# Filler matmuls on the tensor engine around the modulation, layer-start and routing waits

A Trainium2 kernel in raw Bass, reviewed for correctness before it was run.

## The reference

~~~python
import jax, jax.numpy as jnp
from jax import lax
import numpy as np
D_MODEL = 1024
BATCH = 1
SEQ = 128
DEPTH = 2
DEC_BATCH = 1
DEC_SEQ = 256
PAST_LEN = 128
GRID_W = 64
N_Q_HEADS = 8
N_KV_HEADS = 2
GQA_GROUP = N_Q_HEADS // N_KV_HEADS
HEAD_DIM = 64
AXIS_DIM = HEAD_DIM // 2
ATTN_WIDTH = N_Q_HEADS * HEAD_DIM
KV_WIDTH = N_KV_HEADS * HEAD_DIM
ROPE_THETA = 10000.0
Q_BLOCK = 128
HGRN_HEADS = 4
HGRN_K = 128
HGRN_V = 128
HGRN_WIDTH = HGRN_HEADS * HGRN_K
HGRN_CHUNK = 64
N_EXPERTS = 16
N_GROUPS = 4
EXPERTS_PER_GROUP = N_EXPERTS // N_GROUPS
TOP_K = 2
D_FF = 512
EPS = 1e-6
IN_WIDTHS = (ATTN_WIDTH, KV_WIDTH, KV_WIDTH, HGRN_WIDTH, HGRN_WIDTH, HGRN_WIDTH, HGRN_WIDTH, HGRN_WIDTH, D_MODEL, D_MODEL)
IN_COLS = ATTN_WIDTH + 2 * KV_WIDTH + 5 * HGRN_WIDTH + 2 * D_MODEL
kernel_name = 'hybrid_gqa_hgrn2_moe_diffusion_step'
F32 = jnp.float32
def split_points():
    pts, acc = [], 0
    for w in IN_WIDTHS[:-1]:
        acc += w
        pts.append(acc)
    return pts
def rms_norm(x, w):
    xf = x.astype(F32)
    y = xf * lax.rsqrt(jnp.mean(xf * xf, axis=-1, keepdims=True) + EPS)
    return (y * w.astype(F32)).astype(x.dtype)
def modulation(silu_cond, w_mod_l, b_mod_l):
    m = silu_cond @ w_mod_l + b_mod_l
    return jnp.split(m[:, None, :], 6, axis=-1)
def modulate(x, w, shift, scale):
    return rms_norm(x, w) * (1 + scale) + shift
def axial_rope_tables(n_tokens):
    rows = n_tokens // GRID_W
    row_ids = jnp.repeat(jnp.arange(rows), GRID_W).astype(F32)
    col_ids = jnp.tile(jnp.arange(GRID_W), rows).astype(F32)
    inv_freq = ROPE_THETA ** (-jnp.arange(0, AXIS_DIM, 2, dtype=F32) / AXIS_DIM)
    ang_r = row_ids[:, None] * inv_freq[None, :]
    ang_c = col_ids[:, None] * inv_freq[None, :]
    ang = jnp.concatenate([ang_r, ang_r, ang_c, ang_c], axis=-1)
    return jnp.cos(ang), jnp.sin(ang)
def apply_axial_rope(x, cos, sin):
    quarter = AXIS_DIM // 2
    def rot_half(u):
        return jnp.concatenate([-u[..., quarter:], u[..., :quarter]], axis=-1)
    rotated = jnp.concatenate([rot_half(x[..., :AXIS_DIM]), rot_half(x[..., AXIS_DIM:])], axis=-1)
    return (x.astype(F32) * cos + rotated.astype(F32) * sin).astype(x.dtype)
def block_attention(q, k, v):
    b, hkv, g, t, hd = q.shape
    nb = t // Q_BLOCK
    qb = q.reshape(b, hkv, g, nb, Q_BLOCK, hd).transpose(3, 0, 1, 2, 4, 5)
    kf, vf = k.astype(F32), v.astype(F32)
    scale = hd ** -0.5
    def one_block(qblk):
        s = jnp.einsum('bhgqd,bhkd->bhgqk', qblk.astype(F32), kf) * scale
        p = jax.nn.softmax(s, axis=-1)
        return jnp.einsum('bhgqk,bhkd->bhgqd', p, vf).astype(q.dtype)
    out = lax.map(one_block, qb)
    return out.transpose(1, 2, 3, 0, 4, 5).reshape(b, hkv * g, t, hd)
def hgrn_chunk_scan(q, k, v, log_f, s0):
    b, h, t, _ = q.shape
    dv = v.shape[-1]
    nc = t // HGRN_CHUNK
    def to_chunks(a):
        return a.reshape(b, h, nc, HGRN_CHUNK, a.shape[-1]).transpose(2, 0, 1, 3, 4).astype(F32)
    incl = jnp.tril(jnp.ones((HGRN_CHUNK, HGRN_CHUNK), dtype=bool))[:, :, None]
    def step(state, blk):
        qc, kc, vc, gc = blk
        bcum = jnp.cumsum(gc, axis=2)
        o_inter = jnp.einsum('bhck,bhkv->bhcv', qc * jnp.exp(bcum), state)
        diff = bcum[:, :, :, None, :] - bcum[:, :, None, :, :]
        decay = jnp.exp(jnp.where(incl, diff, -jnp.inf))
        scores = jnp.einsum('bhtk,bhsk,bhtsk->bhts', qc, kc, decay)
        o_intra = jnp.einsum('bhts,bhsv->bhtv', scores, vc)
        b_last = bcum[:, :, -1:, :]
        k_dec = kc * jnp.exp(b_last - bcum)
        new_state = jnp.exp(b_last[:, :, 0, :])[..., None] * state + jnp.einsum('bhsk,bhsv->bhkv', k_dec, vc)
        return new_state, o_inter + o_intra
    s_final, o = lax.scan(step, s0.astype(F32), (to_chunks(q), to_chunks(k), to_chunks(v), to_chunks(log_f)))
    return o.transpose(1, 2, 0, 3, 4).reshape(b, h, t, dv), s_final
def layer_lower_bounds(lb_logits):
    p = jax.nn.softmax(lb_logits.astype(F32), axis=0)
    return jnp.cumsum(p, axis=0) - p[0:1]
def hgrn_branch(h_q, h_ff, h_fb, h_i, h_g, lb_f, lb_b, hnorm_w, s0_f, s0_b):
    b, t, _ = h_q.shape
    def heads(a, d):
        return a.reshape(b, t, HGRN_HEADS, d).transpose(0, 2, 1, 3)
    q = heads(jax.nn.silu(h_q.astype(F32)), HGRN_K) * (HGRN_K ** -0.5)
    v = heads(h_i.astype(F32), HGRN_V)
    def gates(hf, lb):
        f = lb + (1.0 - lb) * jax.nn.sigmoid(hf.astype(F32))
        return heads(1.0 - f, HGRN_K), heads(jnp.log(f), HGRN_K)
    k_f, lf_f = gates(h_ff, lb_f)
    k_b, lf_b = gates(h_fb, lb_b)
    o_f, s_f = hgrn_chunk_scan(q, k_f, v, lf_f, s0_f)
    def flip(a):
        return jnp.flip(a, axis=2)
    o_b, s_b = hgrn_chunk_scan(flip(q), flip(k_b), flip(v), flip(lf_b), s0_b)
    o = o_f + flip(o_b)
    o = rms_norm(o, hnorm_w) * jax.nn.silu(heads(h_g.astype(F32), HGRN_V))
    o = o.transpose(0, 2, 1, 3).reshape(b, t, HGRN_WIDTH).astype(h_q.dtype)
    return o, s_f, s_b
def token_mixer(h, lw, rope, ctx):
    b, t, _ = h.shape
    a_q, a_k, a_v, h_q, h_ff, h_fb, h_i, h_g, g_attn, g_hgrn = jnp.split(h @ lw['w_in'], split_points(), axis=-1)
    q = rms_norm(a_q.reshape(b, t, N_Q_HEADS, HEAD_DIM), lw['q_norm']).transpose(0, 2, 1, 3)
    k = rms_norm(a_k.reshape(b, t, N_KV_HEADS, HEAD_DIM), lw['k_norm']).transpose(0, 2, 1, 3)
    v = a_v.reshape(b, t, N_KV_HEADS, HEAD_DIM).transpose(0, 2, 1, 3)
    if ctx is None:
        keys, vals = k, v
        s0_f = jnp.zeros((b, HGRN_HEADS, HGRN_K, HGRN_V), F32)
        s0_b = jnp.zeros((b, HGRN_HEADS, HGRN_K, HGRN_V), F32)
    else:
        ctx_k, ctx_v, s0_f, s0_b = ctx
        cos, sin = rope
        q = apply_axial_rope(q, cos, sin)
        k = apply_axial_rope(k, cos, sin)
        keys = jnp.concatenate([k, ctx_k.astype(k.dtype)], axis=2)
        vals = jnp.concatenate([v, ctx_v.astype(v.dtype)], axis=2)
    attn = block_attention(q.reshape(b, N_KV_HEADS, GQA_GROUP, t, HEAD_DIM), keys, vals)
    attn = attn.transpose(0, 2, 1, 3).reshape(b, t, ATTN_WIDTH)
    rec, s_f, s_b = hgrn_branch(h_q, h_ff, h_fb, h_i, h_g, lw['lb_f'], lw['lb_b'], lw['hnorm'], s0_f, s0_b)
    merged = (jax.nn.sigmoid(g_attn) * (attn @ lw['w_br_attn'])
              + jax.nn.sigmoid(g_hgrn) * (rec @ lw['w_br_hgrn']))
    return merged @ lw['w_out'], (k, v, s_f, s_b)
def moe_ffn(h, lw):
    b, t, d = h.shape
    xt = h.reshape(b * t, d)
    scores = jax.nn.sigmoid((xt @ lw['w_router']).astype(F32))
    sel = scores + lw['b_router'].astype(F32)
    grp_score = lax.top_k(sel.reshape(-1, N_GROUPS, EXPERTS_PER_GROUP), TOP_K)[0].sum(-1)
    best = jnp.argmax(grp_score, axis=-1)
    in_group = (jnp.arange(N_EXPERTS) // EXPERTS_PER_GROUP)[None, :] == best[:, None]
    _, idx = lax.top_k(jnp.where(in_group, sel, -jnp.inf), TOP_K)
    w = jnp.take_along_axis(scores, idx, axis=-1)
    w = w / jnp.sum(w, axis=-1, keepdims=True)
    gates = jnp.sum(jax.nn.one_hot(idx, N_EXPERTS, dtype=F32) * w[..., None], axis=1)
    act = jax.nn.silu(jnp.einsum('nd,edf->nef', xt, lw['w_gate'])) * jnp.einsum('nd,edf->nef', xt, lw['w_up'])
    y = jnp.einsum('nef,efd->nd', act * gates[..., None].astype(act.dtype), lw['w_down'])
    return y.reshape(b, t, d)
def run_layer(x, silu_cond, lw, rope, ctx):
    sh1, sc1, g1, sh2, sc2, g2 = modulation(silu_cond, lw['w_mod'], lw['b_mod'])
    out, ctx_tensors = token_mixer(modulate(x, lw['norm1'], sh1, sc1), lw, rope, ctx)
    x = x + g1 * out
    x = x + g2 * moe_ffn(modulate(x, lw['norm2'], sh2, sc2), lw)
    return x, ctx_tensors
def setup_inputs(seed: int = 0) -> dict:
    key = jax.random.key(seed)
    ks = jax.random.split(key, 32)
    def nrm(k, shape, scale=1.0):
        return jax.random.normal(k, shape, F32) * scale
    return {
        'x_prompt': nrm(ks[0], (BATCH, SEQ, D_MODEL)),
        'x_sample': nrm(ks[1], (DEC_BATCH, DEC_SEQ, D_MODEL)),
        'cache_k': nrm(ks[2], (DEC_BATCH, DEPTH, N_KV_HEADS, PAST_LEN, HEAD_DIM)),
        'cache_v': nrm(ks[3], (DEC_BATCH, DEPTH, N_KV_HEADS, PAST_LEN, HEAD_DIM)),
        'state_fwd': nrm(ks[4], (DEC_BATCH, DEPTH, HGRN_HEADS, HGRN_K, HGRN_V), 0.5),
        'state_bwd': nrm(ks[5], (DEC_BATCH, DEPTH, HGRN_HEADS, HGRN_K, HGRN_V), 0.5),
        'c': nrm(ks[6], (DEC_BATCH, D_MODEL)),
        'c_ctx': nrm(ks[7], (D_MODEL,)),
        'norm1_w': 1.0 + nrm(ks[8], (DEPTH, D_MODEL), 0.02),
        'norm2_w': 1.0 + nrm(ks[9], (DEPTH, D_MODEL), 0.02),
        'w_mod': nrm(ks[10], (DEPTH, D_MODEL, 6 * D_MODEL), 0.5 * D_MODEL ** -0.5),
        'b_mod': nrm(ks[11], (DEPTH, 6 * D_MODEL), 0.02),
        'w_in': nrm(ks[12], (DEPTH, D_MODEL, IN_COLS), D_MODEL ** -0.5),
        'q_norm_w': 1.0 + nrm(ks[13], (DEPTH, HEAD_DIM), 0.02),
        'k_norm_w': 1.0 + nrm(ks[14], (DEPTH, HEAD_DIM), 0.02),
        'hgrn_lb_fwd': 1.0 + nrm(ks[15], (DEPTH, HGRN_WIDTH), 0.1),
        'hgrn_lb_bwd': 1.0 + nrm(ks[16], (DEPTH, HGRN_WIDTH), 0.1),
        'hgrn_norm_w': 1.0 + nrm(ks[17], (DEPTH, HGRN_V), 0.02),
        'w_br_attn': nrm(ks[18], (DEPTH, ATTN_WIDTH, D_MODEL), ATTN_WIDTH ** -0.5),
        'w_br_hgrn': nrm(ks[19], (DEPTH, HGRN_WIDTH, D_MODEL), HGRN_WIDTH ** -0.5),
        'w_out': nrm(ks[20], (DEPTH, D_MODEL, D_MODEL), D_MODEL ** -0.5),
        'w_router': nrm(ks[21], (D_MODEL, N_EXPERTS), D_MODEL ** -0.5),
        'b_router': nrm(ks[22], (N_EXPERTS,), 0.01),
        'w_exp_gate': nrm(ks[23], (DEPTH, N_EXPERTS, D_MODEL, D_FF), D_MODEL ** -0.5),
        'w_exp_up': nrm(ks[24], (DEPTH, N_EXPERTS, D_MODEL, D_FF), D_MODEL ** -0.5),
        'w_exp_down': nrm(ks[25], (DEPTH, N_EXPERTS, D_FF, D_MODEL), D_FF ** -0.5),
    }
def reference(x_prompt, x_sample, cache_k, cache_v, state_fwd, state_bwd, c, c_ctx,
              norm1_w, norm2_w, w_mod, b_mod, w_in, q_norm_w, k_norm_w, hgrn_lb_fwd, hgrn_lb_bwd,
              hgrn_norm_w, w_br_attn, w_br_hgrn, w_out, w_router, b_router,
              w_exp_gate, w_exp_up, w_exp_down):
    lb_f_all = layer_lower_bounds(hgrn_lb_fwd)
    lb_b_all = layer_lower_bounds(hgrn_lb_bwd)
    def layer_weights(l):
        return {'norm1': norm1_w[l], 'norm2': norm2_w[l], 'w_mod': w_mod[l], 'b_mod': b_mod[l],
                'w_in': w_in[l], 'q_norm': q_norm_w[l], 'k_norm': k_norm_w[l],
                'lb_f': lb_f_all[l], 'lb_b': lb_b_all[l], 'hnorm': hgrn_norm_w[l],
                'w_br_attn': w_br_attn[l], 'w_br_hgrn': w_br_hgrn[l], 'w_out': w_out[l],
                'w_router': w_router, 'b_router': b_router,
                'w_gate': w_exp_gate[l], 'w_up': w_exp_up[l], 'w_down': w_exp_down[l]}
    silu_ctx = jax.nn.silu(c_ctx)[None, :]
    xp = x_prompt
    ks_out, vs_out, sf_out, sb_out = [], [], [], []
    for l in range(DEPTH):
        xp, (kc, vc, sf, sb) = run_layer(xp, silu_ctx, layer_weights(l), None, None)
        ks_out.append(kc)
        vs_out.append(vc)
        sf_out.append(sf)
        sb_out.append(sb)
    new_cache_k = jnp.stack(ks_out, axis=1)
    new_cache_v = jnp.stack(vs_out, axis=1)
    new_state_fwd = jnp.stack(sf_out, axis=1)
    new_state_bwd = jnp.stack(sb_out, axis=1)
    rope = axial_rope_tables(x_sample.shape[1])
    silu_c = jax.nn.silu(c)
    xs = x_sample
    for l in range(DEPTH):
        ctx = (cache_k[:, l], cache_v[:, l], state_fwd[:, l], state_bwd[:, l])
        xs, _ = run_layer(xs, silu_c, layer_weights(l), rope, ctx)
    return (xp, xs, new_cache_k, new_cache_v, new_state_fwd, new_state_bwd)
_drawn_inputs = setup_inputs
def setup_inputs(seed=0):
    import zlib
    import numpy as np
    out = dict(_drawn_inputs(seed))
    spreads = {}
    factors = {'cache_k': 3.142,
     'state_fwd': 8.0,
     'state_bwd': 8.0,
     'norm1_w': 2.798,
     'q_norm_w': 8.0,
     'k_norm_w': 2.86,
     'hgrn_norm_w': 4.239}
    for name, (base, spread) in spreads.items():
        noise = np.random.default_rng([zlib.crc32(name.encode()), seed]).standard_normal(out[name].shape)
        drawn = base * np.exp(spread * noise) if base else spread * noise
        out[name] = __import__('jax').numpy.asarray(drawn.astype(out[name].dtype))
    for name, factor in factors.items():
        out[name] = (out[name] * factor).astype(out[name].dtype)
    return out
~~~

## The kernel before

This version passed the check below.

Parts that the change does not touch are left out, as marked.

~~~python
from contextlib import ExitStack
import numpy as np
import concourse.bass as bass
from concourse import mybir
F32 = mybir.dt.float32
I32 = mybir.dt.int32
U8 = mybir.dt.uint8
ALU = mybir.AluOpType
ACT = mybir.ActivationFunctionType
AX = mybir.AxisListType
P = 128
D = 1024
KC = D // P
NT = 3
TOK = NT * P
DEPTH = 2
NQ, NKV, HD = 8, 2, 64
HH, HK = 4, 128
SEG = HH * NT
NE, NG, EPG = 16, 4, 4
FF = 512
BLK = 64
EPS = 1e-6
GRID_W = 64
ROPE_THETA = 10000.0
MAX_EXTRA = 12
YROWS = (NE + MAX_EXTRA) * BLK
XROWS = YROWS + BLK
FAR = 10000.0
NLOAD = NE - 2
MODS = 12
MOD_FIRST = 4
MOD_BEHIND = {"hq": 4, "fb": 6}
MOD_LEV = 8
COL_MODS = [0, 1, 2, 3, 12, 13, 14, 15]
ROW_MODS = [m for m in range(DEPTH * MODS) if m not in COL_MODS]
# ... lines 37 to 45 left out
MIX_UNITS = [mix_units(L) for L in range(DEPTH)]
MIX_SLOTS = 4
NU = [len(u) for u in MIX_UNITS]
UNIT_NO = [{u: n for n, u in enumerate(units)} for units in MIX_UNITS]
LAST_GROUP = {"q": NT - 1, "kv": NT - 1, "hq": HH - 1, "ff": HH - 1, "fb": HH - 1, "i": NT - 1, "g": NT - 1,
# ... lines 51 to 75 left out
GROUPS = [groups(L) for L in range(DEPTH)]
ALL_GROUPS = [(L, g) for L in range(DEPTH) for g in GROUPS[L]]
GROUP_NO = {lg: n for n, lg in enumerate(ALL_GROUPS)}
# ... lines 79 to 85 left out
UNIT_SLOT = [unit_slots(L)[0] for L in range(DEPTH)]
SLOT_LOADS = [[UNIT_SLOT[L].count(s) for s in range(9)] for L in range(DEPTH)]
EXPERT_LOADS = [8] * 3 + [7] * 3 + [1] * 3
FIRST_EXPERTS = [sorted(range(MIX_SLOTS), key=lambda s: unit_slots(L)[1][s]) + [4, 5] for L in range(DEPTH)]
def held_before(L, n):
    return max(i for i in range(n) if UNIT_SLOT[L][i] == UNIT_SLOT[L][n])
ATT_STEPS = 4 * NT
ATT_AT = {g: k for k, g in enumerate([("hq", 3)] + [("ff", h) for h in range(HH)] + [("fb", h) for h in range(HH)]
                                     + [("i", t) for t in range(NT)] + [("g", 0), ("g", 1)])}
NLEV = 7
LEV_STEPS = NLEV + 1
LEV_TILES = LEV_STEPS * NT
O_BANK = (6, 7, 2)
SMALL_LOADS = 16 * 9
# ... lines 100 to 103 left out
NCONST = 784
def shape_constants():
# ... lines 106 to 120 left out
    sign = np.tile(np.repeat([-1.0, 1.0], 16), 2).astype(np.float32)
# ... lines 122 to 131 left out
def build(nc, a, o):
    y_prompt, y_sample, new_k, new_v, new_sf, new_sb = o
    mod_scr = nc.dram_tensor("mod_scr", [DEPTH, 2, 6 * D], F32, kind="Internal").ap()
    y_scr = nc.dram_tensor("y_scr", [YROWS, D], F32, kind="Internal").ap()
    x_scr = nc.dram_tensor("x_scr", [XROWS, D], F32, kind="Internal").ap()
    with ExitStack() as ctx:
        def sb(name, shape, dt=F32):
            return ctx.enter_context(nc.sbuf_tensor(name, shape, dt))
        def sem(name):
            return ctx.enter_context(nc.semaphore(name))
# ... lines 142 to 149 left out
        gen = hT_gen[:, KC * TOK:KC * TOK + 9240]
        const = sb("const", [P, NCONST])
        masks = sb("masks", [P, LEV_STEPS, P], U8)
        prow = sb("prow", [48, P])
# ... lines 154 to 171 left out
        nov = sb("nov", [1, NE], I32)
        ident = const[:, C_ID:C_ID + P]
        tri = const[:, C_TRI:C_TRI + P]
        ones = const[:, C_ONE:C_ONE + P]
        iota = const[:, C_IOTA:C_IOTA + BLK]
        S = ring[:, 4:6, :].rearrange("p a b -> p (a b)")
        Q = S[:, 0:1536].rearrange("p (t c) -> p t c", t=NT)
# ... lines 179 to 184 left out
        PT = S[:, 7168:7936].rearrange("p (u k) -> p u k", u=2)
        AT = S[:, 1536:3072].rearrange("p (s t) -> p s t", s=SEG)
        E = [S[:, 3072:4608], S[:, 4608:6144]]
        orow = E[1].rearrange("p (t c) -> p t c", t=NT)
        MB = modb[:, 0:2].rearrange("p a b c -> p (a b c)")
        attnT = MB[:, 0:1536].rearrange("p (r t) -> p r t", r=4)
        W = [S[:, 6144:7680], MB[:, 1536:3072]]
        LR = (E, W)
# ... lines 193 to 234 left out
        pG = [ctx.enter_context(nc.psum_tensor(f"pG{i}", [P, 512], F32)) for i in range(2)]
        pS = ctx.enter_context(nc.psum_tensor("pS", [P, 2, 512], F32))
        pX = [ctx.enter_context(nc.psum_tensor(f"pX{i}", [P, 512], F32)) for i in range(4)]
# ... lines 238 to 364 left out
        EVAC = {
# ... lines 366 to 388 left out
        def _(sp):
# ... lines 390 to 394 left out
            sp.dma_start(prow[32:48, :], a["norm1_w"].rearrange("l (k c) -> (l k) c", k=KC)).then_inc(setup_in, 16)
            sp.dma_start(const[:, :], a["consts"]).then_inc(setup_in, 16)
            ov = sp.alloc_register("sp_further")
            sp.reg_mov(ov, 0)
# ... lines 399 to 429 left out
            for L in range(DEPTH):
# ... lines 431 to 480 left out
                def behind(p, c0, c):
                    n, e, s0 = p * 2 + c0, p * 2 + c, 3 * ((c + 1) % 2)
                    sp.wait_ge(e_gate, p * 2 + (L * NE + c0 + 1))
                    further_done(n, gate_and_up=True)
                    expert(L, e, s0, 0)
                    sp.wait_ge(e_up, p * 2 + (L * NE + c0 + 1))
# ... lines 487 to 506 left out
        def _(pool):
# ... lines 508 to 525 left out
            for L in range(DEPTH):
# ... lines 527 to 545 left out
                for n in range(2 * NT):
# ... lines 547 to 556 left out
                    if t > 0:
                        link(last)
                        cos = const[:, C_COS + HD * (t - 1):C_COS + HD * t]
                        sin = const[:, C_SIN + HD * (t - 1):C_SIN + HD * t].rearrange("p (a b c) -> p a b c", a=2, b=2)
                        A = scratch[:, 0:HD * heads].rearrange("p (h d) -> p h d", h=heads)
                        B = scratch[:, 512:512 + HD * heads].rearrange("p (h d) -> p h d", h=heads)
# ... lines 563 to 626 left out
        def _(act):
# ... lines 628 to 720 left out
            for L in range(DEPTH):
# ... lines 722 to 821 left out
                act.reg_mov(further_l, 0)
                def expert_of(p, c, load=True):
                    n = p * 2 + (L * NE + c)
                    b = c % 2
# ... lines 826 to 872 left out
        def _(dve):
# ... lines 874 to 1028 left out
            for L in range(DEPTH):
# ... lines 1030 to 1193 left out
                def ranks(out, x, n):
# ... lines 1195 to 1198 left out
                    b4 = cmp2[:, 0:16 * n].rearrange("p (n j i) -> p n j i", j=4, i=4)
                    before = const[:, C_BEFORE:C_BEFORE + 16]
                    dve.tensor_tensor(a4, xi, xj, ALU.is_gt)
                    link(dve.tensor_tensor(b4, xi, xj, ALU.is_equal))
# ... lines 1203 to 1228 left out
                dve.wait_ge(rt_pos, L + 1)
                link(dve.tensor_tensor(posm, t3(bank[4][:, 0:NT * NE]), t3(t48), ALU.add))
                dve.tensor_copy(pos, bank[4][:, 0:NT * NE])
                dve.tensor_copy(cnt, bank[4][:, NT * NE:NT * NE + NE])
                link(dve.tensor_tensor(Pm[:, :, :, :], iota.unsqueeze(1).unsqueeze(1).broadcast_to([P, NT, 2, BLK]),
                                       posm[:, :, 0:2].unsqueeze(3).broadcast_to([P, NT, 2, BLK]),
                                       ALU.is_equal))
                dve.sem_inc(e_P, 1)
                link(dve.tensor_scalar(novf, cnt, float(BLK), None, ALU.is_gt))
                for b in range(2, TOK // BLK):
                    link(dve.scalar_tensor_tensor(novf, cnt, float(BLK * b), novf, ALU.is_gt, ALU.add))
                dve.tensor_copy(nov[:, :], novf[0:1, :])
                link(dve.tensor_tensor_scan(ovs, ones[:, 0:NE], novf, 0.0, ALU.mult, ALU.add))
                link(dve.tensor_tensor(ovs, ovs, novf, ALU.subtract))
                link(dve.scalar_tensor_tensor(ob, ovs, float(BLK), const[:, C_OB:C_OB + NE], ALU.mult, ALU.add))
                link(dve.scalar_tensor_tensor(t3(idxa), t3(pos), float(BLK), bc(ob, [P, NT, NE], 1),
                                              ALU.is_ge, ALU.mult))
                link(dve.tensor_tensor(idxa, idxa, pos, ALU.add))
                link(dve.tensor_tensor(t3(idxa), t3(idxa), bc(const[:, C_E64:C_E64 + NE], [P, NT, NE], 1), ALU.add))
                for c, oh in enumerate((oh0, oh1)):
                    link(dve.tensor_tensor(t48, idxa, oh, ALU.mult))
                    link(dve.tensor_reduce(idxf[:, NT * c:NT * (c + 1)], t3(t48), AX.X, ALU.add))
                dve.tensor_copy(idx[:, :, :].rearrange("p c t -> p (c t)"), idxf).then_inc(route_ready, 1)
                dve.wait_ge(route_ready, L + 1)
                def expert_of(p, c, turned=True):
                    n = p * 2 + (L * NE + c)
                    dve.wait_ge(e_up, n + 1)
                    dve.wait_ge(e_silu, n + 2)
                    dve.tensor_tensor(by_pairs(actb), pairs(bank[3][:, 0:256]), pairs(gsil),
                                      ALU.mult).then_inc(e_act, 1)
                    dve.wait_ge(e_aTp, n + 1)
                    dve.tensor_copy(aT_dst(aT), aT_src(5)).then_inc(e_aT, 1)
                    if turned:
                        dve.wait_ge(e_xTp, p * 2 + (NLOAD * L + c))
                        dve.tensor_copy(xT_view(xT[1 - c % 2]), xT_src(4)).then_inc(e_xT, 1)
                    more = dve.value_load(nov[0:1, bass.ds(p * 2 + c, 1)], min_val=0, max_val=5)
                    with dve.If(more > 0):
                        with dve.Fori(0, more):
                            b = dve.snap(further)
                            dve.wait_ge(v_pe, b * 4 + 4)
                            dve.tensor_copy(xT_view(xT_o), xT_src(7)).then_inc(v_dve, 1)
                            dve.wait_ge(v_pe, b * 4 + 5)
                            dve.wait_ge(v_act, b + 1)
                            dve.tensor_tensor(by_pairs(act_o), pairs(bank[7][:, 0:256]), pairs(gsil_o),
                                              ALU.mult).then_inc(v_dve, 1)
                            dve.wait_ge(v_pe, b * 4 + 6)
                            dve.tensor_copy(aT_dst(aT_o), aT_src(6)).then_inc(v_dve, 1)
                            dve.wait_ge(v_pe, b * 4 + 7)
                            dve.wait_ge(v_dma, b * 32 + Y0)
                            dve.tensor_copy(y_o, bank[7]).then_inc(v_dve, 1)
                            dve.reg_add(further, further, 1)
                for c in range(3):
                    expert_of(0, c, c > 0)
                with dve.Fori(0, 6) as p:
                    expert_of(p, 3)
                    expert_of(p, 4)
                expert_of(6, 3, False)
            dve.wait_ge(gate_in, 16 * 4 * DEPTH)
            for t in range(NT):
                combine(DEPTH - 1, t, 0)
                combine(DEPTH - 1, t, 1)
        @block.tensor
        def _(pe):
            def transpose(out, in_, n=P):
                return pe.transpose(out, in_, ident[0:n, 0:n])
            def unit_in(L, name):
                s, n = landed_n(L, name)
                pe.wait_ge(landed[s], n)
                if name[0] in ("wba", "wbh"):
                    return ring[:, s, :].rearrange("p (k n) -> p k n", k=4)
                return ring[:, s, :].rearrange("p (k n) -> p k n", k=KC)
            def bank_read(n):
                L, (kind, i) = ALL_GROUPS[n]
                s, count = EVAC[kind](L, i)
                pe.wait_ge(s, count)
            def start_group(L, name):
                n = gno(L, name)
                if n >= 2:
                    bank_read(n - 2)
                return bank[n % 2]
            def finish_group(ins):
                ins.then_inc(group, 1)
            def mod(L, m):
                w = unit_in(L, ("mod", m))
                ps = start_group(L, ("mod", m))
                if m == 0:
                    pe.wait_ge(layer_in, 16 * DEPTH)
                for k in range(KC // 4):
                    for q in range(4):
                        pe.matmul(ps[32 * q:32 * q + 32, :], cst[:, 2 * q + k, :, :].rearrange("p c r -> p (c r)"),
                                  w[:, 2 * q + k, :], start=(k == 0), stop=False)
                for q in range(4):
                    r = 4 * (m % MODS) + q
                    ins = pe.matmul(ps[32 * q:32 * q + 32, P * q:P * (q + 1)], ident[:, r:r + 1].broadcast_to([P, 32]),
                                    brow[:, m // MODS, :], start=False, stop=True)
                finish_group(ins)
            def mod_sum(L, m):
                ps = start_group(L, ("ms", m))
                pe.wait_ge(mod_evac, m + 1)
                r = 32 * (m % 2)
                finish_group(pe.matmul(ps[r:r + 32, :], const[:, C_SEL:C_SEL + 32], mod_parts(m),
                                       start=True, stop=True))
            def mods_behind(L, kind):
                if L == 0 and kind in MOD_BEHIND:
                    m = MOD_BEHIND[kind]
                    mod(L, m)
                    mod(L, m + 1)
                    mod_sum(L, m)
                    mod_sum(L, m + 1)
            def mod_cols(L, m):
                ps = start_group(L, ("mc", m))
                pe.wait_ge(mod_evac, m + 1)
                for c in range(4):
                    ins = pe.matmul(ps[:, 2 * c:2 * c + 2], mod_parts(m)[:, P * c:P * (c + 1)],
                                    const[:, C_SEL:C_SEL + 32:16], start=True, stop=True)
                finish_group(ins)
            def rows(L, name, w, width, t):
                ps = start_group(L, name)
                for k in range(KC):
                    ins = pe.matmul(ps[:, 0:width], hT[:, k, t * P:(t + 1) * P], w[:, k, 0:width],
                                    start=(k == 0), stop=(k == KC - 1))
                finish_group(ins)
            def cols(L, name, w, c0, src, nk):
                ps = start_group(L, name)
                for k in range(nk):
                    ins = pe.matmul(ps[:, 0:TOK], w[:, k, c0:c0 + P], src[:, k, :], start=(k == 0), stop=(k == nk - 1))
                finish_group(ins)
            def norm_turn(n, t):
                pe.wait_ge(h_ready, NT * n + t + 1)
                for hf in range(2):
                    for c in range(4):
                        k = 4 * hf + c
                        ins = transpose(bank[2 + 2 * t + hf][:, P * c:P * (c + 1)], hrow[:, t, P * k:P * (k + 1)])
                    ins.then_inc(hT_made, 1)
            def logits(L, t):
                pe.wait_ge(hT_v, NT * (2 * L + 1) + t + 1)
                pe.wait_ge(hT_a, NT * (2 * L + 1) + t + 1)
                for k in range(KC):
                    ins = pe.matmul(bank[2][0:NE, P * t:P * (t + 1)], wr[:, k, :], hT[:, k, P * t:P * (t + 1)],
                                    start=(k == 0), stop=(k == KC - 1))
                return ins
            def att(L, k):
                if k < ATT_STEPS:
                    r, t = k // NT, k % NT
                    k0, nk = (0, P) if t == 0 else (P, 3 * P)
                    if k >= 1:
                        pe.wait_ge(at_exp, 2 * (ATT_STEPS * L + k))
                    for u in range(2):
                        ins = pe.matmul(bank[2 + u][:, 0:nk], qTa[64 * u:64 * u + 64, r, t * P:(t + 1) * P],
                                        kT[64 * u:64 * u + 64, r // 2, k0:k0 + nk], start=True, stop=True)
                    ins.then_inc(at_scores, 1)
                if 1 <= k <= ATT_STEPS:
                    nb = 1 if (k - 1) % NT == 0 else 3
                    pe.wait_ge(at_prob, ATT_STEPS * L + k)
                    if k >= 2:
                        pe.wait_ge(at_PTv, ATT_STEPS * L + k - 1)
                        pe.wait_ge(at_PTa, ATT_STEPS * L + k - 1)
                    for u in range(2):
                        for b in range(nb):
                            ins = transpose(bank[4 + u][:, P * b:P * (b + 1)], prob[:, (k - 1) % 2, u, P * b:P * (b + 1)])
                    ins.then_inc(at_PT, 1)
                if k >= 2:
                    kk = k - 2
                    r, t = kk // NT, kk % NT
                    blocks = [0] if t == 0 else [1, 2, 3]
                    pe.wait_ge(at_PTv, ATT_STEPS * L + kk + 1)
                    pe.wait_ge(at_PTa, ATT_STEPS * L + kk + 1)
                    if kk >= 1:
                        pe.wait_ge(at_outv, ATT_STEPS * L + kk)
                    g0 = HD * (r // 2)
                    for u in range(2):
                        for i, b in enumerate(blocks):
                            ins = pe.matmul(bank[6][64 * u:64 * u + 64, 0:P], Vt[:, b, g0:g0 + HD],
                                            PT[:, u, P * i:P * (i + 1)], start=(i == 0), stop=(i == len(blocks) - 1))
                    ins.then_inc(at_out, 1)
            def lev(L, s):
                pe.wait_ge(lv_W, LEV_STEPS * L + s + 1)
                for t in range(NT):
                    u = NT * s + t
                    if u >= 4:
                        pe.wait_ge(lv_mask, LEV_TILES * L + u - 3)
                    for h in range(HH):
                        c = (h * NT + t) * P
                        lhs = LR[s % 2][0][:, c:c + P]
                        rhs = (LR[s % 2][1] if s > 0 else qh)[:, c:c + P]
                        ins = pe.matmul(bank[2 + u % 4][:, P * h:P * (h + 1)], lhs, rhs, start=True, stop=True)
                    ins.then_inc(lv_mm, 1)
            def kd(L, i):
                d, t = i // 2, ((0, 1), (0, 2))[i // 2][i % 2]
                pe.wait_ge(fin_W, 4 * L + 2)
                pe.wait_ge(lv_mask, LEV_TILES * (L + 1))
                for h in range(HH):
                    c = (h * NT + t) * P
                    ins = transpose(bank[2 + i][:, P * h:P * (h + 1)], E[d][:, c:c + P])
                ins.then_inc(kd_T, 1)
            def block64(dst_gate, dst_up, x, wg, wu):
                last = []
                for dst, w in ((dst_gate, wg), (dst_up, wu)):
                    if w is None:
                        continue
                    for k in range(KC):
                        for hf in range(2):
                            ins = pe.matmul(dst[64 * hf:64 * hf + 64, 0:256], x[:, k, :], w[:, k, 256 * hf:256 * (hf + 1)],
                                            start=(k == 0), stop=(k == KC - 1))
                    last.append(ins)
                return last[-1]
            def gather01(dst, hf):
                for k in range(4):
                    for t in range(NT):
                        ins = pe.matmul(dst[:, P * k:P * (k + 1)], hrow[:, t, P * (4 * hf + k):P * (4 * hf + k + 1)],
                                        Pm[:, t, :, :].rearrange("p e s -> p (e s)"), start=(t == 0), stop=(t == NT - 1))
                return ins
            def down64(dst, x, w):
                for k in range(4):
                    for hf in range(2):
                        ins = pe.matmul(dst[64 * hf:64 * hf + 64, :], x[:, k, :], w[:, k, 512 * hf:512 * (hf + 1)],
                                        start=(k == 0), stop=(k == 3))
                return ins
            def turn(dst, src, n, c0=0):
                for c in range(c0, n):
                    ins = transpose(dst[:, P * c:P * (c + 1)], src[:, P * c:P * (c + 1)])
                return ins
            further = pe.alloc_register("pe_further")
            pe.reg_mov(further, 0)
            pe.sem_inc(v_pe, V0)
            pe.wait_ge(setup_in, 16 * 6)
            pe.wait_ge(prow_silu, 1)
            transpose(bank[2][:, 0:48], prow[:, :], 48).then_inc(prow_T, 1)
            pe.wait_ge(cst_ready, 1)
            for L in range(DEPTH):
                if L > 0:
                    pe.wait_ge(e_y, NE * L + 1)
                else:
                    for m in range(MOD_FIRST):
                        mod(L, m)
                        if m == 2:
                            for t in range(NT):
                                norm_turn(2 * L, t)
                        mod_cols(L, m)
                w = None
                for t in range(NT):
                    if L > 0:
                        norm_turn(2 * L, t)
                    pe.wait_ge(hT_v, NT * 2 * L + t + 1)
                    pe.wait_ge(hT_a, NT * 2 * L + t + 1)
                    if w is None:
                        w = unit_in(L, ("q", 0))
                    rows(L, ("q", t), w, 512, t)
                w = unit_in(L, ("kv", 0))
                for t in range(NT):
                    rows(L, ("kv", t), w, 256, t)
                w = unit_in(L, ("hq", 0))
                for h in range(HH - 1):
                    cols(L, ("hq", h), w, P * h, hT, KC)
                for t in range(NT):
                    pe.wait_ge(qk_ready, 2 * NT * L + t + 1)
                    turn(bank[2 + t], Q[:, t, :], 4).then_inc(qk_T, 1)
                pe.wait_ge(qk_ready, 2 * NT * (L + 1))
                pe.wait_ge(ctx_in, 16 * 5 * (L + 1))
                for gk in range(NKV):
                    for b in range(4):
                        ins = transpose(bank[5 + gk][:, P * b:P * (b + 1)],
                                        Kd[:, b, gk, :, :].rearrange("p u d -> p (u d)"))
                    ins.then_inc(qk_T, 1)
                cols(L, ("hq", HH - 1), w, P * (HH - 1), hT, KC)
                pe.wait_ge(qT_ready, NT * (L + 1))
                pe.wait_ge(kT_ready, NKV * (L + 1))
                att(L, 0)
                mods_behind(L, "hq")
                for kind in ("ff", "fb"):
                    w = unit_in(L, (kind, 0))
                    for h in range(HH):
                        cols(L, (kind, h), w, P * h, hT, KC)
                        att(L, ATT_AT[(kind, h)])
                    mods_behind(L, kind)
                for kind in ("i", "g"):
                    w = unit_in(L, (kind, 0))
                    for t in range(NT):
                        rows(L, (kind, t), w, 512, t)
                        if (kind, t) in ATT_AT:
                            att(L, ATT_AT[(kind, t)])
                    mods_behind(L, kind)
                pe.wait_ge(at_outv, ATT_STEPS * (L + 1))
                for j in range(KC):
                    if j % 4 == 0:
                        w = unit_in(L, ("ga", j // 4))
                    cols(L, ("ga", j), w, P * (j % 4), hT, KC)
                    m = MOD_LEV * (L + 1) + j
                    if j > 0:
                        (mod_cols if m - 1 in COL_MODS else mod_sum)(L, m - 1)
                    lev(L, j)
                    mod(L, m)
                (mod_cols if m in COL_MODS else mod_sum)(L, m)
                w = unit_in(L, ("wba", 0))
                for j in range(KC):
                    cols(L, ("wba", j), w, P * j, attnT, 4)
                    if j == 1:
                        for i in range(4):
                            kd(L, i)
                    if j == 2:
                        pe.wait_ge(vrow_ready, NT * (L + 1))
                        for d, b, i, t in ((0, 2, 0, 0), (1, 4, 2, 0), (0, 3, 1, 1), (1, 5, 3, 2)):
                            pe.wait_ge(kd_Tv, 4 * (L + 1))
                            for h in range(HH):
                                ins = pe.matmul(bank[b][:, P * h:P * (h + 1)], kdT[d][:, i % 2, P * h:P * (h + 1)],
                                                v_rows[:, t, P * h:P * (h + 1)], start=True, stop=True)
                            ins.then_inc(st_mm, 1)
                    if j == 3:
                        pe.wait_ge(fin_W, 4 * (L + 1))
                        for t in range(NT):
                            if t > 0:
                                pe.wait_ge(st_ready, 4 * (L + 1))
                            for h in range(HH):
                                sgm = h * NT + t
                                out = bank[O_BANK[t]][:, P * h:P * (h + 1)]
                                ins = pe.matmul(out, AT[:, sgm, :], v_rows[:, t, P * h:P * (h + 1)], start=True,
                                                stop=(t == 0))
                                if t > 0:
                                    s_f, s_b = (St, St2) if t == 1 else (St2, St)
                                    pe.matmul(out, W[1][:, sgm * P:(sgm + 1) * P], s_f[:, 0, h, :], start=False, stop=False)
                                    ins = pe.matmul(out, W[0][:, sgm * P:(sgm + 1) * P], s_b[:, 1, h, :], start=False,
                                                    stop=True)
                            ins.then_inc(o_mm, 1)
                for t in range(NT):
                    pe.wait_ge(o_ready, NT * L + t + 1)
                    turn(bank[3 + t], orow[:, t, :], 4).then_inc(o_T, 1)
                pe.wait_ge(rec_ready, NT * (L + 1))
                wh = unit_in(L, ("gh", 0))
                wb = None
                for j in range(KC):
                    if j == 4:
                        wh = unit_in(L, ("gh", 1))
                    cols(L, ("gh", j), wh, P * (j % 4), hT, KC)
                    if wb is None:
                        wb = unit_in(L, ("wbh", 0))
                    cols(L, ("wbh", j), wb, P * j, recT, HH)
                pe.wait_ge(merged, KC * (L + 1))
                w = [None, None]
                for n in range(2 * NT):
                    i, t = n % 2, n // 2
                    if t == 0:
                        w[i] = unit_in(L, ("wo", i))
                    ps = start_group(L, ("wo", n))
                    for k in range(KC):
                        ins = pe.matmul(ps, mergedS[:, k, t * P:(t + 1) * P], w[i][:, k, :], start=(k == 0),
                                        stop=(k == KC - 1))
                    finish_group(ins)
                    if n >= 2 * (NT - 1):
                        norm_turn(2 * L + 1, i)
                logits(L, 0)
                logits(L, 1)
                norm_turn(2 * L + 1, NT - 1)
                logits(L, NT - 1).then_inc(rt_log, 1)
                pe.wait_ge(rt_logv, L + 1)
                for t in range(NT):
                    ins = transpose(bank[3][:, NE * t:NE * (t + 1)], rlog[0:NE, P * t:P * (t + 1)], NE)
                ins.then_inc(rt_T, 1)
                pe.wait_ge(rt_sel, L + 1)
                for t in range(NT + 1):
                    before = list(range(min(t, NT)))
                    for i, tt in enumerate(before):
                        ins = pe.matmul(bank[4][:, NE * t:NE * (t + 1)], ones, selm[:, NE * tt:NE * (tt + 1)],
                                        start=(i == 0), stop=(t == NT and i == NT - 1))
                    if t < NT:
                        ins = pe.matmul(bank[4][:, NE * t:NE * (t + 1)], tri, selm[:, NE * t:NE * (t + 1)],
                                        start=(t == 0), stop=True)
                ins.then_inc(rt_pos, 1)
                pe.wait_ge(e_P, L + 1)
                for i in range(2):
                    bank_read(gno(L, GROUPS[L][-1]) - i)
                for hf in range(2):
                    gather01(bank[4 * hf], hf).then_inc(e_gather, 1)
                pe.wait_ge(e_xT01, 2 * (L + 1))
                def expert_of(p, c, turned=True):
                    n = p * 2 + (L * NE + c)
                    b = c % 2
                    s0, nth = ((0, 0), (3, 0), (6, 0), (0, p + 1), (3, p + 1))[c]
                    wg, wu = (weights[s0 + i].rearrange("p (k n) -> p k n", k=KC) for i in range(2))
                    wd = weights[s0 + 2].rearrange("p (k n) -> p k n", k=4)
                    pe.wait_ge(landed[s0], landed_e(L, s0, nth))
                    pe.wait_ge(e_silu, n + 1)
                    block64(bank[2], None, xT[b], wg, None).then_inc(e_gate, 1)
                    pe.wait_ge(landed[s0 + 1], landed_e(L, s0 + 1, nth))
                    pe.wait_ge(e_act, n + 1)
                    block64(None, bank[3], xT[b], None, wu).then_inc(e_up, 1)
                    if turned:
                        pe.wait_ge(x_got[1 - b], p * 32 + (NLOAD // 2 * 32 * L + 32 * ((c + 1) // 2)))
                        turn(bank[4], xrow[1 - b], 2)
                    pe.wait_ge(e_act, n + 2)
                    turn(bank[5], actb, 2).then_inc(e_aTp, 1)
                    if turned:
                        turn(bank[4], xrow[1 - b], 4, 2).then_inc(e_xTp, 1)
                    pe.wait_ge(e_aT, n + 1)
                    pe.wait_ge(landed[s0 + 2], landed_e(L, s0 + 2, nth))
                    pe.wait_ge(e_y, n + 1)
                    down64(bank[1], aT, wd).then_inc(e_down, 1)
                    pe.wait_ge(route_ready, L + 1)
                    more = pe.value_load(nov[0:1, bass.ds(p * 2 + c, 1)], min_val=0, max_val=5)
                    with pe.If(more > 0):
                        with pe.Fori(0, more):
                            b = pe.snap(further)
                            pe.wait_ge(xo_first, 32 * (L + 1))
                            pe.wait_ge(xo_got, b * 32 + 1)
                            pe.wait_ge(v_dve, b * 4 + 1)
                            turn(bank[7], xrow_o, 4).then_inc(v_pe, 1)
                            pe.wait_ge(v_dve, b * 4 + 2)
                            block64(bank[6], bank[7], xT_o, wg, wu).then_inc(v_pe, 1)
                            pe.wait_ge(v_dve, b * 4 + 3)
                            turn(bank[6], act_o, 2).then_inc(v_pe, 1)
                            pe.wait_ge(v_dve, b * 4 + 4)
                            down64(bank[7], aT_o, wd).then_inc(v_pe, 1)
                            pe.reg_add(further, further, 1)
                    if turned:
                        pe.wait_ge(e_xT, p * 2 + (NLOAD * L + c))
                for c in range(3):
                    expert_of(0, c, c > 0)
                with pe.Fori(0, 6) as p:
                    expert_of(p, 3)
                    expert_of(p, 4)
                expert_of(6, 3, False)
_INS = ["x_prompt", "x_sample", "cache_k", "cache_v", "state_fwd", "state_bwd", "c", "c_ctx", "norm1_w", "norm2_w",
        "w_mod", "b_mod", "w_in", "q_norm_w", "k_norm_w", "hgrn_lb_fwd", "hgrn_lb_bwd", "hgrn_norm_w", "w_br_attn",
        "w_br_hgrn", "w_out", "w_router", "b_router", "w_exp_gate", "w_exp_up", "w_exp_down"]
_OUTS = [(1, P, D), (1, 2 * P, D), (1, DEPTH, NKV, P, HD), (1, DEPTH, NKV, P, HD),
         (1, DEPTH, HH, HK, HK), (1, DEPTH, HH, HK, HK)]
def kernel(**inputs):
    import numpy as _np
    import concourse.bacc as _bacc
    from concourse import mybir as _mybir
    from concourse.bass_utils import run_bass_kernel_spmd as _run
    nc = _bacc.Bacc("TRN2", target_bir_lowering=False, num_devices=1)
    arrays, aps = {}, {}
    def given(name, a):
        arrays[f"in_{name}_dram"] = a
        aps[name] = nc.dram_tensor(f"in_{name}_dram", a.shape, _mybir.dt.from_np(a.dtype), kind="ExternalInput").ap()
    for name in _INS:
        given(name, _np.ascontiguousarray(inputs[name]))
    consts, masks = shape_constants()
    given("consts", consts)
    given("masks", masks)
    outs = [nc.dram_tensor(f"out_{i}_dram", s, F32, kind="ExternalOutput").ap() for i, s in enumerate(_OUTS)]
    build(nc, aps, outs)
    r = _run(nc, [arrays], core_ids=[0])
    return tuple(r.results[0][f"out_{i}_dram"] for i in range(len(_OUTS)))
~~~

## The change

The tensor engine idles at several waits: for the first modulation weights, at the start of the second layer, and around the router. The change adds a helper, `idle_products(n, b)`, that issues `n` full-width matmuls of the identity against the constant table into PSUM bank `b` and discards the result. Keeping the array active through those waits should hold its clock at the high rate for the real matmuls that follow. Each call names a bank meant to be idle at that point, so no semaphore is added.

~~~diff
--- before.py
+++ after.py
@@ -1359,8 +1359,11 @@
                     for c in range(4):
                         k = 4 * hf + c
                         ins = transpose(bank[2 + 2 * t + hf][:, P * c:P * (c + 1)], hrow[:, t, P * k:P * (k + 1)])
                     ins.then_inc(hT_made, 1)
+            def idle_products(n, b):
+                for _ in range(n):
+                    pe.matmul(bank[b], ident, const[:, 0:512], start=True, stop=True)
             def logits(L, t):
                 pe.wait_ge(hT_v, NT * (2 * L + 1) + t + 1)
                 pe.wait_ge(hT_a, NT * (2 * L + 1) + t + 1)
                 for k in range(KC):
@@ -1457,10 +1460,12 @@
             pe.wait_ge(cst_ready, 1)
             for L in range(DEPTH):
                 if L > 0:
                     pe.wait_ge(e_y, NE * L + 1)
+                    idle_products(24, 2)
                 else:
                     for m in range(MOD_FIRST):
+                        idle_products(7 if m == 0 else 3, 7)
                         mod(L, m)
                         if m == 2:
                             for t in range(NT):
                                 norm_turn(2 * L, t)
@@ -1576,14 +1581,16 @@
                     if n >= 2 * (NT - 1):
                         norm_turn(2 * L + 1, i)
                 logits(L, 0)
                 logits(L, 1)
+                idle_products(3, 5)
                 norm_turn(2 * L + 1, NT - 1)
                 logits(L, NT - 1).then_inc(rt_log, 1)
                 pe.wait_ge(rt_logv, L + 1)
                 for t in range(NT):
                     ins = transpose(bank[3][:, NE * t:NE * (t + 1)], rlog[0:NE, P * t:P * (t + 1)], NE)
                 ins.then_inc(rt_T, 1)
+                idle_products(5, 5)
                 pe.wait_ge(rt_sel, L + 1)
                 for t in range(NT + 1):
                     before = list(range(min(t, NT)))
                     for i, tt in enumerate(before):
~~~

## The check

The check is the build for the chip, then a run in the instruction-level simulator with its race detector on. The run must end, and the outputs must be finite and agree with the reference within bounds. The ways it can end:

A. it passes
B. a data race: two accesses to the same memory (SBUF, PSUM or DRAM) that nothing orders, a PSUM bank conflict among them
C. a semaphore race: a wait that different increments can meet, or an increment or clear that is not ordered with a wait and can change what the wait sees
D. deadlock or hang: instructions wait on each other for ever, whether the build finds the cycle, the simulator stops, or the run times out
E. NaN or inf turns up in an output or on the way
F. wrong values: finite, but they differ from the reference by more than the check allows
G. a read of memory that was never written or still holds another tile's data, or an access out of bounds
H. the build refuses the kernel: no space, an operand or instruction that the hardware rules do not allow, or a check of the builder such as low-precision accumulation
I. the chip stops the program with an error

## The review, before the run

The helper writes 128 partitions by 512 fp32 columns, a whole bank, with `start=True, stop=True`. It overwrites whatever the bank held. It has no wait and no increment, so each call is safe only if the bank's last contents have been read and nobody else uses the bank at that time.

**Operands and build.** `ident` and `const` are already needed by `transpose(bank[2][:, 0:48], prow[:, :], 48)`, which follows `pe.wait_ge(setup_in, 16 * 6)`. The output is 512 fp32 columns, one bank. `pe.matmul(ps, ...)` in the `wo` loop already takes an unsliced bank. Safe.

**Semaphore counts.** No increments or waits are added, so all counts are unchanged and no new cycle can form.

**`idle_products(24, 2)` at layer 1.** It follows `pe.wait_ge(e_y, NE * L + 1)`. The 3 + 12 + 1 = 16 expert calls are then through their output. Bank 2 holds the gate product. PE already waited `e_act` at `n + 2` for the last expert, and DVE increments that only after `e_silu` at `n + 2`, so the read of bank 2 is over. Overflow blocks use banks 6 and 7. The next writer is `norm_turn(2 * L, 0)`, on PE in order. Safe, unless hidden code uses bank 2 as scratch.

**`idle_products(3, 5)` after `logits(L, 1)`.** `norm_turn(2L+1, 1)` filled banks 4 and 5. `logits(L, 1)` waits `hT_v` and `hT_a` for `t = 1`, so both are drained. The following `norm_turn` for `t = 2` uses 6 and 7. Safe.

**`idle_products(5, 5)` after `rt_T`.** The router uses banks 2, 3 and 4, and the gather uses 0 and 4. Bank 5 is next written by `turn(bank[5], actb, 2)` on PE. Safe.

**`idle_products(7 if m == 0 else 3, 7)` at layer 0.** This place deserves the least trust. For `m` = 0, 1 and 2 bank 7 holds nothing that visible code needs. After `mod(L, 2)`, however, the loop runs `norm_turn(2 * L, t)` for all three `t`. The target is `bank[2 + 2 * t + hf]`, so `t = 2, hf = 1` gives 2 + 4 + 1 = bank 7. It then holds the transposed features 512 to 1023 of the last token tile.

PE continues with `mod_cols(L, 2)`, then `m = 3`, and the filler writes bank 7 three times. The waits in between are `bank_read(n - 2)` and `pe.wait_ge(mod_evac, m + 1)`. These cover modulation groups only. The waits on `hT_v` and `hT_a` come after the whole `m` loop.

The drain very likely cannot come earlier. `COL_MODS` lists 0 to 3: shift in 0 and 1, scale in 2 and 3. `mod_cols` turns them into per-partition columns, which fit being applied while `hT` is drained. The second half needs the scale from `m = 3`, whose `mod_cols` follows the filler in PE order. The reader would thus be ordered after the filler, through the group semaphore.

That gives no race report. The reader would find `ident.T @ const[:, 0:512]`, a copy of the constant table, in place of normalised activations. Half the features of 128 sample tokens would be wrong from layer 0, and attention would carry that into the other sample tile.

**Alternatives.** If the drain were a plain copy that waits only for `hT_made`, nothing would order it against the filler, and the result would be a race on bank 7. The constants are finite. The table may include the iota, up to 63, which could push the gates far into saturation, so a non-finite value is possible but less likely.

Chances: A 4%, B 17%, C 1%, D 1%, E 9%, F 65%, G 1%, H 1%, I 1%.

Forecast: F

## The result

The version produced NaN or inf.

~~~text
NonfiniteError: dt.float32@hT_gen_set+4608:[[12312, 128], [1, 1536]]_acted has 6035 nonfinite elements, 3.069559733072917%
~~~

## The repair

A later version passed the same check. Against the failing version:

~~~diff
--- before.py
+++ after.py
@@ -1458,19 +1458,20 @@
             pe.wait_ge(prow_silu, 1)
             transpose(bank[2][:, 0:48], prow[:, :], 48).then_inc(prow_T, 1)
             pe.wait_ge(cst_ready, 1)
             for L in range(DEPTH):
                 if L > 0:
                     pe.wait_ge(e_y, NE * L + 1)
                     idle_products(24, 2)
                 else:
                     for m in range(MOD_FIRST):
-                        idle_products(7 if m == 0 else 3, 7)
+                        if m < MOD_FIRST - 1:
+                            idle_products(7 if m == 0 else 3, 7)
                         mod(L, m)
                         if m == 2:
                             for t in range(NT):
                                 norm_turn(2 * L, t)
                         mod_cols(L, m)
                 w = None
                 for t in range(NT):
                     if L > 0:
                         norm_turn(2 * L, t)
~~~

## Why

**The fault.** The trip m = 3 of the layer-0 loop runs `idle_products(7 if m == 0 else 3, 7)` while bank 7 still holds data that has not been read.

PE takes the loop in program order. At m = 2, after `mod(L, 2)`, it runs `norm_turn(2 * L, t)` for t = 0, 1, 2. Each call writes `bank[2 + 2 * t + hf]`. The pair t = 2, hf = 1 gives 2 + 4 + 1 = 7, so bank 7 receives the transposed chunks k = 4 to 7 of the last token tile. PE then runs `mod_cols(L, 2)`, and at m = 3 it issues three full-bank products into bank 7 with `start=True`.

Each product is `ident.T @ const[:, 0:512]`, which is the first 512 columns of the constant table. After them, column P·c + j of bank 7 holds column P·c + j of the table instead of feature chunk 4 + c of token j.

Nothing between the two writes waits for bank 7 to be emptied. `bank_read(n - 2)` and `mod_evac` belong to the modulation groups. The PE waits on `hT_v` and `hT_a` come only after the m loop.

The drain is in lines left out. The failing call carries no semaphore, yet dropping it alone makes the check pass. Something therefore read bank 7 after the filler, and a drain that had already finished would not have been affected. The report is of values and not of a race, which agrees with a drain held back until the m = 3 modulation columns exist.

**From finite junk to the message.** The named tensor has rows of 12312 = 3072 + 9240 elements, the extent of `hT_gen`. Offset 4608 is 3072 + 1536, so it is columns 1536 to 3071 of `gen`. The count fits: 6035 / (128 · 1536) = 3.0696 %. The width 1536 equals `HH * TOK`, the size of an HGRN quantity for all heads and tokens.

A likely path, not shown, is the gate logarithm. In layer 0 the lower bound `jnp.cumsum(p, axis=0) - p[0:1]` is zero, so f is a bare sigmoid and `jnp.log(f)` is −inf once the sigmoid underflows. Large table entries in place of normalised activations could drive it there.

**The repair.** `if m < MOD_FIRST - 1` skips the call for m = 3 and keeps it for m = 0, 1 and 2. With `MOD_FIRST = 4`, those three calls all precede the `norm_turn` that fills bank 7. The overwrite is gone, so this is a cure and not a silencing. The calls into bank 2 at layer 1 and into bank 5 around the router stay in the passing version. They do not by themselves make the check fail.

**Not settled.** The evidence does not show which operation wrote the buffer named `_acted`, which constants lie in the first 512 columns, or whether the logarithm, an exponential or a sum over tokens made the first non-finite value. It also does not show the drain's own waits.

## On a chip

Yes, a chip would compute with the wrong data too. The PSUM page of the Trainium skill says that a matmul carrying the first-of-group flag overwrites its output and that PSUM writes land in issue order, so the constants would replace the transposed activations there as well. Whether NaN, inf or only wrong numbers came out there is not shown by any run; the chip's activation tables may be one thing it depends on.

## The review in hindsight

The review named the cause but chose another letter: it forecast F at 65 % and gave E 9 %. The deciding step was the index count, "`t = 2, hf = 1` gives 2 + 4 + 1 = bank 7", followed by the check that no wait before the m = 3 filler covers the drain. Its prediction that the reader would be ordered after the filler also fits the result.

The step that went wrong was "a non-finite value is possible but less likely". It saw that the gates might be pushed "far into saturation" and drew from this that a non-finite value was possible. It then ranked that below finite wrong values without following the gate to its next operation.

The reference was enough to raise that chance. The lower bound is exactly zero in layer 0, and `heads(jnp.log(f), HGRN_K)` takes the logarithm of the bare sigmoid. Non-finite values on the way count before outputs are compared. Which operation actually failed is still not shown.

## What to carry to other kernels

A discarded matmul still overwrites its PSUM output, here a whole bank, so treat filler work as a producer and list every write to its PSUM bank and the reads that must come between, trip by trip, with computed indices worked out. A bank that is idle on one trip of a loop may be live on the next when a conditional inside the loop fills it. A clean race report does not protect the data: if the reader happens to be ordered after both writes, it simply reads the second one. When forecasting the symptom, follow the wrong data through logarithms and exponentials before assuming it stays finite.
